# A change to a kernel

A Trainium2 kernel in Tile. Each change is traced through the code before it is run; then its result is given, and at the end why.

## The inputs

From the reference program:

~~~python
D_MODEL = 1024
BATCH = 1
SEQ = 512
DEPTH = 1
HEAD_DIM = 64
SSD_HEADS = 16
SSD_GROUPS = 2
SSD_STATE = 128
SSD_CONV = 4
SSD_CHUNK = 128
SSD_WIDTH = SSD_HEADS * HEAD_DIM
SSD_BC_WIDTH = SSD_GROUPS * SSD_STATE
SSD_XBC_WIDTH = SSD_WIDTH + 2 * SSD_BC_WIDTH
FOX_HEADS = 16
FOX_WIDTH = FOX_HEADS * HEAD_DIM
Q_BLOCK = 128
MIX_WIDTH = SSD_WIDTH + FOX_WIDTH
D_FF = 2816
FFN_CONV = 3
NORM_EPS = 1e-6
Z_END = SSD_WIDTH
XBC_END = Z_END + SSD_XBC_WIDTH
DT_END = XBC_END + SSD_HEADS
Q_END = DT_END + FOX_WIDTH
K_END = Q_END + FOX_WIDTH
V_END = K_END + FOX_WIDTH
IN_COLS = V_END + FOX_HEADS
PLE_DIM = 256
EPS = 1e-6
RET_HEADS = 4
RET_DK = 128
RET_DV = 128
RET_CHUNK = 128
SWA_HEADS = 8
SWA_KV_HEADS = 2
SWA_GROUP = SWA_HEADS // SWA_KV_HEADS
SWA_HD = 64
WINDOW = 128
N_GROUPS = 4
EXPERTS_PER_GROUP = 8
N_EXPERTS = N_GROUPS * EXPERTS_PER_GROUP
EXPERT_FF = 256
TOP_K = 2
RET_QK = RET_HEADS * RET_DK
RET_V = RET_HEADS * RET_DV
SWA_Q = SWA_HEADS * SWA_HD
def setup_inputs(seed=0):
    out = dict(first_inputs(seed))
    for name, value in second_inputs(seed + 1).items():
        if name != "x":
            out[name + "_2"] = value
    return out
def setup_inputs(seed=0):
    import zlib
    import numpy as np
    out = dict(_drawn_inputs(seed))
    spreads = {}
    factors = {'fox_q_norm_w': 6.348,
     'fox_k_norm_w': 5.681,
     'ffn_conv_b': 2.714,
     'mix_norm_g_2': 3.065,
     'ret_gn_g_2': 5.331,
     'ret_gn_b_2': 5.211,
     'q_norm_g_2': 8.0,
     'k_norm_g_2': 6.74,
     'attn_sinks_2': 115.165,
     'ffn_norm_g_2': 2.806,
     'b_router_group_2': 18.085,
     'b_router_expert_2': 6.475,
     'ple_gate_norm_g_2': 38.424,
     'ple_norm_g_2': 125.081}
    for name, (base, spread) in spreads.items():
        noise = np.random.default_rng([zlib.crc32(name.encode()), seed]).standard_normal(out[name].shape)
        drawn = base * np.exp(spread * noise) if base else spread * noise
        out[name] = jnp.asarray(drawn.astype(out[name].dtype))
    for name, factor in factors.items():
        out[name] = (out[name] * factor).astype(out[name].dtype)
    return out
~~~

## The kernel

This version passes the check below. Parts that the changes do not touch are left out, as marked.

~~~python
import math
from contextlib import ExitStack, contextmanager, nullcontext
import numpy as np
import concourse.bass as bass
import concourse.tile as tile
from concourse import mybir
F32 = mybir.dt.float32
F32R = mybir.dt.float32r
BF16 = mybir.dt.bfloat16
I32 = mybir.dt.int32
AF = mybir.ActivationFunctionType
OP = mybir.AluOpType
AX = mybir.AxisListType
PSUM = bass.MemoryType.PSUM
DRAM = bass.MemoryType.DRAM
T = 512
NT = 4
D = 1024
# ... lines 19 to 27 left out
N_EXP = 32
SLOTS = 64
RING = (2, 3)
EXTRA = (2, 2)
FFN_SPLIT = 1
RING2 = 15
# ... lines 34 to 39 stand in the diff
    return np.ascontiguousarray(w.reshape(k // 128, 128, f // 128, 128).transpose(2, 1, 0, 3).reshape(f // 128, 128, k))
def _tiles_b(w, n=256):
    k, f = w.shape
    return np.ascontiguousarray(w.reshape(k // 128, 128, f // n, n).transpose(2, 1, 0, 3).reshape(f // n, 128, k // 128 * n))
def _constants():
# ... lines 45 to 67 left out
    return off, np.ascontiguousarray(np.concatenate([np.asarray(v, np.float32) for v in c.values()], axis=1))
CONST_OFF, CONST = _constants()
COLS_OFF, ROWS_OFF = {}, {}
def _pack(parts, off):
# ... lines 72 to 75 left out
    return np.ascontiguousarray(np.concatenate([v for _, v in parts], axis=1))
def _prepare(inp):
    g = {k: np.asarray(v) for k, v in inp.items()}
    a = {}
    a["x"] = g["x"].reshape(T, D)
    w = g["w_in"][0]
    dtf = np.concatenate([w[:, DT0:DT0 + 16], w[:, F0:F0 + 16]], axis=1)
# ... lines 83 to 85 left out
    a["wqkv"] = np.stack([_tiles_b(w[:, o:o + 1024]) for o in (Q0, K0, V0)], axis=1)
    a["wout"] = _tiles_b(g["w_out"][0])
    up = _tiles_a(g["w_up"][0])
    a["wup"] = np.stack([up[:FF_TILES], up[FF_TILES:]], axis=1)
    a["wdown"] = np.stack([_tiles_b(g["w_down"][0][h * 1408:(h + 1) * 1408]) for h in range(2)])
    w2 = g["w_in_2"][0]
    a["w2a"] = _tiles_a(np.concatenate([w2[:, RQ0:RV0], w2[:, RG0:SQ0], w2[:, GR0:]], axis=1))
    a["w2b"] = _tiles_b(np.concatenate([w2[:, RV0:RG0], w2[:, SQ0:GR0]], axis=1))
# ... lines 94 to 97 left out
    gap = np.zeros((D, 4), np.float32)
    a["wr"] = _tiles_b(np.concatenate([g["w_router_group_2"][0], gap, g["w_router_expert_2"][0]], axis=1), 40)[0]
    gu = np.concatenate([g["w_exp_gate_2"][0], g["w_exp_up_2"][0]], axis=2)
    a["wgu"] = gu.reshape(N_EXP, KB, 128, 512).transpose(0, 2, 1, 3).reshape(N_EXP, 128, KB * 512)
    a["wdn"] = g["w_exp_down_2"][0].reshape(N_EXP, 2, 128, 1024).transpose(0, 2, 1, 3).reshape(N_EXP, 128, 2048)
    a["wpleg"] = _tiles_b(g["w_ple_gate_2"][0], 512)
    a["wple"] = g["w_ple_2"][0].reshape(2, 128, 1024)
    a["pT"] = g["p_2"][0, 0].T.reshape(2, 128, 512).transpose(1, 0, 2).reshape(128, 1024)
    cw = np.concatenate([g["ssd_conv_w"][0], g["ssd_conv_b"][0][None]], axis=0)
    cw = cw.reshape(5, 12, 128)[:, XBC_ORDER].transpose(2, 1, 0).reshape(128, 60)
    fw = np.concatenate([g["ffn_conv_w"][0], g["ffn_conv_b"][0][None]], axis=0)
    fw = fw.reshape(4, 2, FF_TILES, 128).transpose(3, 2, 1, 0).reshape(128, FF_TILES * 8)
    two = lambda v: np.concatenate([v, v])[:, None]
    a["cols"] = _pack([
# ... lines 112 to 114 left out
        ("gng", g["ret_gn_g_2"][0].reshape(4, 128).T), ("gnb", g["ret_gn_b_2"][0].reshape(4, 128).T),
        ("n_ffn2", g["ffn_norm_g_2"][0].reshape(KB, 128).T),
        ("n_pleg", g["ple_gate_norm_g_2"][0].reshape(KB, 128).T),
    ], COLS_OFF)
    rows = [
# ... lines 120 to 126 left out
    a["rows"] = _pack([(k, v[None]) for k, v in rows], ROWS_OFF)
# ... lines 128 to 138 left out
class Chip:
    def __init__(self, tc, ctx, a, dbg=None):
# ... lines 141 to 143 left out
        self.const = ctx.enter_context(tc.tile_pool(name="const", bufs=1))
# ... lines 145 to 147 left out
        self.small = ctx.enter_context(tc.tile_pool(name="small", bufs=2))
        self.psum = ctx.enter_context(tc.tile_pool(name="psum", bufs=1, space=PSUM))
        self.dram = ctx.enter_context(tc.tile_pool(name="dram", bufs=1, space=DRAM))
# ... lines 151 to 155 left out
    def aux(self):
        return self.psum.tile([128, 512], F32, name=self.name("aux"), tag="aux", bufs=4)
    def sm(self, shape, dt=F32, tag=None, bufs=None, pool=None):
        return (pool or self.small).tile(shape, dt, name=self.name(tag), tag=tag, bufs=bufs)
    def split(self, hi, lo, src, engines="sv"):
        nc = self.nc
        if engines[0] == "s":
            nc.scalar.activation(hi, src, AF.Copy)
        else:
            nc.vector.tensor_copy(hi, src)
        (nc.vector if engines[1] == "v" else nc.gpsimd).tensor_tensor(lo, src, hi.bitcast(F32), op=OP.subtract)
    def weights(self, src, engines=None):
        cols = src.shape[-1]
        return self.split_weights(self.fetch(src), engines, cols)
    def fetch(self, src, queue=None):
        raw = self.raw()
        (queue or self.nc.sync).dma_start(raw[:, :src.shape[-1]], src)
# ... lines 173 to 198 left out
    def proj_a(self, xt, src, eat):
        k = src.shape[-1] // 128
        ps = self.acc()
        w = self.weights(src)
        for kb in range(k):
            c = slice(kb * 128, kb * 128 + 128)
            self.mm3(ps, (w[0][:, c], w[1][:, c]), (xt[0][:, kb, :], xt[1][:, kb, :]), kb == 0, kb == k - 1)
        eat(ps)
    def proj_halves(self, xt, srcs, eat):
        ws = [self.weights(src) for src in srcs]
# ... lines 209 to 218 left out
    def proj_b(self, xt, src, eat, n=256):
        k = src.shape[-1] // n
        per = 1024 // n
# ... lines 222 to 227 left out
        per = 1024 // n
# ... lines 229 to 264 left out
        v.tensor_scalar(t.bitcast(I32), ms.bitcast(I32), 1, None, op0=OP.logical_shift_right)
# ... lines 266 to 281 left out
    def transpose(self, out, src, rows=128):
# ... lines 283 to 306 left out
    def columns(self):
# ... lines 308 to 310 left out
        self.rows = self.const.tile([128, 108], F32, name="rows")
# ... lines 312 to 320 left out
def first_mixer(c, xt, zraws):
    tc, nc, a = c.tc, c.nc, c.a
    v, s, pe = nc.vector, nc.scalar, nc.tensor
    xpool = c.tc.alloc_tile_pool(name="x", bufs=1, side="right")
# ... lines 325 to 336 left out
    for kb in range(KB):
# ... lines 338 to 367 left out
    v.scalar_tensor_tensor(gate[:, :, 0:16], dt, -1.0, ea[:, None, :].to_broadcast([128, NT, 16]),
                           op0=OP.mult, op1=OP.mult)
    acs = zp.tile([128, NT, 16], F32, name="acs")
    ps = c.aux()
# ... lines 372 to 374 left out
    sums = c.dram.tile([2, 16, T], F32, name="sums")
    for i in range(2):
        ps = c.aux()
        for t in range(NT):
            if i == 0:
                pe.matmul(ps[:16, t * 128:t * 128 + 128], gate[:, t, 0:16], c.tri, start=True, stop=True)
            else:
                pe.matmul(ps[:16, t * 128:], gate[:, t, 16:32], c.triones[:, :T - t * 128], start=t == 0, stop=t == NT - 1)
        r = c.sm([16, T], tag="sumrow", pool=sp)
# ... lines 384 to 387 left out
    with tc.tile_pool(name="ssd", bufs=1) as p:
        nrow = c.row("n_ssd", p)
        for g in range(2):
# ... lines 391 to 394 left out
            def conv(ps, i):
                cv = lambda k: c.col("conv", (6 * g + i) * 5 + k)
                y = p.tile([128, T], F32, name=c.name("cv"), tag="cv", bufs=3)
                s.activation(y, ps, AF.Identity, bias=cv(4), scale=cv(3))
                for k in (2, 1, 0):
                    sh = 3 - k
                    v.scalar_tensor_tensor(y[:, sh:], ps[:, :T - sh], cv(k), y[:, sh:], op0=OP.mult, op1=OP.add)
                if i < 4:
                    o = p.tile([128, T], F32, name=c.name("xst"), tag="xst", bufs=2)
                else:
                    o = bc[i - 4] = p.tile([128, T], F32, name=c.name("bc"), tag=f"bc{i}", bufs=1)
                s.activation(o, y, AF.Silu)
                if i < 5:
                    pt = c.aux()
# ... lines 409 to 419 left out
            hs = slice(8 * g, 8 * g + 8)
            x4 = xs.rearrange("p t (h d) -> p t h d", h=8)
            bb = lambda ap: ap[:, :, None].to_broadcast([128, 8, 64])
            def outputs(t, de, xd, e, state):
                py = c.aux()
                for h in range(8):
                    pe.matmul(py[:, h * 64:h * 64 + 64], de[:, h], xd[:, h], start=True, stop=True)
# ... lines 427 to 430 left out
                if t:
                    po = c.aux()
# ... lines 433 to 440 left out
                pt = c.aux()
# ... lines 442 to 445 left out
            for t in range(NT):
                tb = slice(t * 128, t * 128 + 128)
                ab = p.tile([128, 8, 128], F32, name=c.name("ab"), tag="ab", bufs=2)
                nc.sync.dma_start(ab, sums[0, hs, tb][None].to_broadcast([128, 8, 128]))
                at = acs[:, t, hs]
                e = c.sm([128, 3, 8], tag="ssde")
                v.tensor_tensor(e[:, 0], ab[:, :, 127], at, op=OP.subtract)
                v.tensor_copy(e[:, 1], ab[:, :, 127])
                v.tensor_copy(e[:, 2], at)
                s.activation(e, e, AF.Exp)
                de = p.tile([128, 8, 128], F32, name=c.name("de"), tag="de", bufs=2)
                for h in range(8):
                    v.tensor_scalar(de[:, h], ab[:, h], at[:, h:h + 1], 0.0, op0=OP.subtract, op1=OP.min)
                s.activation(de, de, AF.Exp)
                pc = c.aux()
                pe.matmul(pc[:, :128], bm[:, tb], cm[:, tb], start=True, stop=True)
                cb = p.tile([128, 128], F32, name=c.name("cb"), tag="cb", bufs=2)
                v.tensor_tensor(cb, pc[:, :128], c.tri, op=OP.mult)
                v.tensor_tensor(de, de, cb[:, None, :].to_broadcast([128, 8, 128]), op=OP.mult)
                x3 = x4[:, t]
                xd = p.tile([128, 8, 64], F32, name=c.name("xd"), tag="xd", bufs=2)
                nc.gpsimd.tensor_tensor(xd, x3, bb(dt[:, t, hs]), op=OP.mult)
                pending.append((t, de, xd, e, state))
                if t < NT - 1:
                    xe = p.tile([128, 8, 64], F32, name=c.name("xe"), tag="xe", bufs=1)
                    nc.gpsimd.tensor_tensor(xe, xd, bb(e[:, 0]), op=OP.mult)
                    pst = c.aux()
# ... lines 473 to 487 left out
    mixf = mixf_pool.tile([128, KB, T], F32, name="mixf")
# ... lines 489 to 491 left out
    with tc.tile_pool(name="fox", bufs=1) as p:
        offs = [0, 128, 384, 768]
        def scores(qs, kd, kl, ncum):
# ... lines 495 to 497 left out
            for t in range(NT):
                n = 128 * (t + 1)
                tb = slice(t * 128, t * 128 + 128)
                sc = c.aux()
# ... lines 502 to 504 left out
                ns = p.tile([128, T], F32, name=c.name("ns"), tag="ns", bufs=3)
# ... lines 506 to 513 left out
        def values(pb, vv, out):
            po = c.aux()
            ptile = [p.tile([128, 1280], F32R, name=c.name("pT"), tag=f"pT{k}", bufs=2) for k in range(2)]
            pos = 0
            for js in ((0,), (1,), (2, 3)):
                pt = c.aux()
# ... lines 520 to 531 left out
                                  ptile[k][:, st:st + n], start=j == 0 and k == 0, stop=j == NT - 1 and k == 1)
            tmp = p.tile([64, T], F32, name=c.name("ot"), tag="ot", bufs=1)
            s.activation(tmp, po[64:128], AF.Copy)
            v.tensor_tensor(out, po[0:64], tmp, op=OP.add)
        kls = [[p.tile([128, T], F32R, name=c.name("kl")) for _ in range(n)] for n in (1, 2)]
        for i in range(2):
# ... lines 538 to 543 stand in the diff
                r = fin.tile([128, NT, 4, 64], F32, name=c.name("qk"), tag=f"qk{i}", bufs=2)
                ss = c.sm([128, NT, 4], tag="qss")
                def eat(tp, ps):
                    ps4 = ps.rearrange("p t (h d) -> p t h d", h=4)
                    sq = fin.tile([128, 2, 4, 64], F32, name=c.name("sq"), tag="sq", bufs=1)
                    s.activation(sq, ps4, AF.Square)
                    s.activation(r[:, 2 * tp:2 * tp + 2], ps4, AF.Copy)
                    v.tensor_reduce(ss[:, 2 * tp:2 * tp + 2], sq, axis=AX.X, op=OP.add)
                c.proj_b(xt, a["wqkv"][hg, i], eat)
                rs = c.rsqrt(ss.rearrange("p t h -> p (t h)"), 1.0 / 64, "qr")
                r3 = r.rearrange("p t h d -> p (t h) d")
                v.tensor_tensor(r3, r3, rs[:, :, None].to_broadcast([128, 16, 64]), op=OP.mult)
                qk.append(r)
            vv = fin.tile([128, NT, 4, 2, 64], F32R, name=c.name("v"), tag="v", bufs=2)
            def eat_v(tp, ps):
                ps4 = ps.rearrange("p t (h d) -> p t h d", h=4)
                t2 = slice(2 * tp, 2 * tp + 2)
# ... lines 561 to 566 stand in the diff
                for ps, src in ((pq, qk[0]), (pk, qk[1])):
                    for t in range(NT):
                        c.transpose(ps[:, t * 128:t * 128 + 128],
                                    src[:, t, 2 * pr:2 * pr + 2].rearrange("p h d -> p (h d)"))
                qs = [p.tile([128, T], F32R, name=c.name("qs"), tag=f"qs{i}", bufs=2) for i in range(2)]
                kd = [p.tile([128, T], F32R, name=c.name("kd"), tag=f"kd{i}", bufs=2) for i in range(2)]
                kl = [k[pr % len(k)] for k in kls]
                kn = c.col("kn")
                for i in range(2):
                    hi, lo = slice(64 * i, 64 * i + 64), slice(64 - 64 * i, 128 - 64 * i)
# ... lines 577 to 581 left out
                for i in range(2):
                    pb = scores(qs[i], kd[i], kl[i], ncum[:, i])
                    pending.append((pb, vv[:, :, 2 * pr + i], mixf[64 * i:64 * i + 64, 2 * hg + pr, :]))
# ... lines 585 to 594 left out
def add_product(c, x, xt, src, done=None):
    for n in range(2):
        c.proj_b(xt, src(n), residual(c, x, n))
# ... lines 598 to 602 left out
    c.proj_bt(xt, [src(2), src(3)], eat)
# ... lines 604 to 609 left out
def resplit(c, xt, src, kbs):
    for kb in kbs:
        c.split(xt[0][:, kb, :], xt[1][:, kb, :], src[:, kb, :])
class Norm:
    def __init__(self, c, x, xt, w, work, tag="xn", bufs=3):
        self.c, self.x, self.xt, self.w = c, x, xt, w
        self.scratch = lambda: c.sm([128, D], tag=tag, bufs=bufs, pool=work)
# ... lines 617 to 620 left out
def ffn(c, x, xt, follow):
    tc, nc, a = c.tc, c.nc, c.a
    v, s = nc.vector, nc.scalar
    extra = c.more_ring(*EXTRA)
    ring = (extra, *EXTRA)
    more = c.more_ring(0, FFN_SPLIT, beside=[ring])
    with tc.tile_pool(name="ffn", bufs=1) as p:
        for half in range(2):
            act = [p.tile([128, FF_HALF, T], F32R, name=c.name("act" + k), tag="act" + k, bufs=1) for k in "hl"]
            def conv(ps, i, j):
                cv = lambda k: c.col("ffconv", (2 * i + j) * 4 + k)
                y = p.tile([128, T], F32, name=c.name("fcv"), tag=f"fcv{j}", bufs=3)
                s.activation(y, ps, AF.Identity, bias=cv(3), scale=cv(2))
                for k in (1, 0):
                    sh = 2 - k
                    v.scalar_tensor_tensor(y[:, sh:], ps[:, :T - sh], cv(k), y[:, sh:], op0=OP.mult, op1=OP.add)
# ... lines 637 to 657 left out
    return norm.xt, extra
def second_mixer(c, x, xt, xtp, xpool, extra):
    tc, nc, a = c.tc, c.nc, c.a
    v, s, pe = nc.vector, nc.scalar, nc.tensor
    p0 = tc.alloc_tile_pool(name="mix2", bufs=1)
    xd = c.dram.tile([NT, 128, D], F32, name="xd")
    for t in range(NT):
        nc.scalar.dma_start(xd[t], x[t])
# ... lines 666 to 672 left out
    xr = p0.tile([128, 4, T], F32, name="xr")
    with tc.tile_pool(name="ret", bufs=1) as p:
        qT = p.tile([128, 4, T], F32, name="rqT")
        kT = p.tile([128, 4, T], F32, name="rkT")
        rv = p.tile([128, NT, 512], F32, name="rv")
        rg = p.tile([128, 4, T], F32, name="rg")
# ... lines 679 to 689 left out
        hb = [slice(h * 128, h * 128 + 128) for h in range(4)]
        def inside(t):
            tb = slice(t * 128, t * 128 + 128)
            ps = c.aux()
# ... lines 694 to 698 left out
        def after(t, state):
            tb = slice(t * 128, t * 128 + 128)
            pk = c.aux()
# ... lines 702 to 704 left out
            v.tensor_tensor(kz, pk.rearrange("p (h d) -> p h d", h=4),
                            rzeta[:, :, None].to_broadcast([128, 4, 128]), op=OP.mult)
            pst = c.aux()
# ... lines 708 to 712 left out
            else:
                for h in range(4):
                    v.scalar_tensor_tensor(new[:, hb[h]], state[:, hb[h]], float(gam[h]), pst[:, hb[h]],
                                           op0=OP.mult, op1=OP.add)
            return new
        def outputs(t, sc, state):
            tb = slice(t * 128, t * 128 + 128)
            py = c.aux()
# ... lines 721 to 736 left out
            pt = c.aux()
# ... lines 738 to 754 left out
    with tc.tile_pool(name="swa", bufs=1) as p:
# ... lines 756 to 776 left out
        for src, ss, n, tg in ((kk, kss, 8, "kr"), (q, qss, 32, "qr2")):
# ... lines 778 to 790 left out
        for g in range(2):
            src = slice(64 * g, 64 * g + 64)
# ... lines 793 to 798 left out
        for pr in range(4):
            pq = c.aux()
            for t in range(NT):
                c.transpose(pq[:, t * 128:t * 128 + 128], q[:, t, 2 * pr:2 * pr + 2].rearrange("p h d -> p (h d)"))
            for i in range(2):
                hi, lo = slice(64 * i, 64 * i + 64), slice(64 - 64 * i, 128 - 64 * i)
                o = p.tile([128, T], F32R, name=f"sqs{2 * pr + i}")
# ... lines 806 to 809 left out
        def values(t, g, pb, nb):
            po = c.aux()
            for b in range(nb):
                pt = c.aux()
# ... lines 814 to 826 left out
        for t in range(NT):
            tb = slice(t * 128, t * 128 + 128)
            nk = 256 if t else 128
            k0 = (t - 1) * 128 if t else 0
            for g in range(2):
# ... lines 832 to 836 left out
                for hh in range(4):
                    h = 4 * g + hh
                    sc = c.aux()
# ... lines 840 to 861 left out
    def gate_s(f):
        gs[f] = gp.tile([128, T], F32, name=c.name("gs"), tag="gs", bufs=4)
        c.proj_a(xt, a["w2a"][20 + f], lambda ps: s.activation(gs[f], ps, AF.Sigmoid))
    with tc.tile_pool(name="merge", bufs=1) as p:
# ... lines 866 to 869 left out
        xr2, xs2 = ([p.tile([128, 4, T], F32R, name=n + k) for k in "hl"] for n in ("xr2", "xs2"))
        resplit(c, xr2, xr, range(4))
        resplit(c, xs2, xs, range(4))
        for i in range(KB // 2):
            w = c.weights(a["w_ret_o_2"][i])
            for j in range(2):
                f = 2 * i + j
                ps = c.acc()
                for kb in range(4):
                    o = slice(j * 512 + kb * 128, j * 512 + kb * 128 + 128)
                    c.mm3(ps, (w[0][:, o], w[1][:, o]), (xr2[0][:, kb, :], xr2[1][:, kb, :]), kb == 0, kb == 3)
                v.tensor_tensor(gsum[:, f], gsum[:, f], ps, op=OP.mult)
        for i in range(KB // 2):
            w = c.weights(a["w_swa_o_2"][i])
            for j in range(2):
# ... lines 885 to 888 left out
                for kb in range(4):
                    o = slice(j * 512 + kb * 128, j * 512 + kb * 128 + 128)
# ... lines 891 to 898 left out
    c.less_ring(extra)
    xpool = tc.alloc_tile_pool(name="x2", bufs=1, side="right")
    x = residual_tiles(c, xpool)
    for t in range(NT):
        nc.sync.dma_start(x[t], xd[t])
    routing = Routing(c, x)
    for n in range(2):
        c.proj_b(xt, a["wout2"][n], residual(c, x, n))
    routing.last(xt, [a["wout2"][n] for n in (2, 3)])
    return xpool, x, routing, pled
class Chunks:
# ... lines 910 to 913 left out
    def tile(self, dt=F32):
        pool, tag, n = self.rings[self.n % len(self.rings)]
        self.n += 1
        return pool.tile([128, 1024], dt, name=self.c.name("wc"), tag=tag, bufs=n)
    def fetch(self, src, queue=None):
        w = self.tile()
        (queue or self.c.nc.sync).dma_start(w, src)
        return w
class Pair:
    def __init__(self, c, p, rows, chunks, wgu, wdn):
# ... lines 924 to 927 left out
        self.rows = rows.tile([64 * self.n, D], F32, name=c.name("ye"), tag="ye", bufs=2)
    def half(self, i):
        return slice(64 * i, 64 * i + 64)
# ... lines 931 to 933 left out
        for kb in range(KB):
# ... lines 935 to 940 left out
    def turn(self):
        c, p, r = self.c, self.p, 64 * self.n
        pt = c.aux()
# ... lines 944 to 947 left out
    def down(self):
        c, r = self.c, 64 * self.n
        ps = [c.acc() for _ in range(2)]
        for j in range(2):
            for n in range(2):
                for i in range(self.n):
                    c.nc.tensor.matmul(ps[n][self.half(i)], self.hT[:, j, self.half(i)],
                                       self.wd[j][i][:, n * 512:n * 512 + 512], start=j == 0, stop=j == 1)
        c.nc.scalar.activation(self.rows[:, :512], ps[0][:r], AF.Copy)
        c.nc.vector.tensor_copy(self.rows[:, 512:], ps[1][:r])
        return self.rows
def overflow(c, x, routing, slot, wt, extra, pled, out):
    tc, nc, a = c.tc, c.nc, c.a
    v, s, pe = nc.vector, nc.scalar, nc.tensor
    iota = routing.cst[:, :256]
    rounds = nc.values_load(extra[0:1, 0:1], min_val=0, max_val=T // SLOTS - 1,
                            skip_runtime_bounds_check_because="the count of tokens bounds it")
    some = nc.values_load(extra[0:1, 1:2], min_val=0, max_val=1, skip_runtime_bounds_check_because="0 or 1")
    wgu, wdn = a["wgu"].rearrange("e p c -> (e p) c"), a["wdn"].rearrange("e p c -> (e p) c")
    with tc.For_i(0, some, 1):
        ring = c.more_ring(2, 5)
        p = tc.alloc_tile_pool(name="over", bufs=1)
        rel = p.tile([128, 2, NT], F32, name="rel")
        v.tensor_scalar(rel, slot, float(N_EXP * SLOTS), None, op0=OP.subtract)
        hf = [_hf_tile(c, routing.p, t) for t in range(NT)]
# ... lines 973 to 979 stand in the diff
        more_rounds(c, p, ring, x, hf, rel, wt, iota, wgu, wdn, rounds)
        xt = BlockTiles(c, routing.p)
        ple = p.tile([128, NT, D], F32, name="ople")
        r = []
        for t in range(NT):
            nc.sync.dma_start(ple[:, t], pled[t])
            xn = c.sm([128, D], tag="x3n", bufs=1, pool=p)
            ss = c.sm([128, 1], tag="nss")
            s.activation(xn, x[t], AF.Square, accum_out=ss)
            r.append(c.rsqrt(ss, 1.0 / D, f"or{t}"))
            c.to_xt(x[t], xt(t))
        for n in range(2):
            w = [gate_weights(c, c.fetch(a["wpleg"][n][:, i * 1024:i * 1024 + 1024]), i) for i in range(4)]
            for t in range(NT):
# ... lines 994 to 996 left out
                ns = slice(n * 512, n * 512 + 512)
# ... lines 998 to 1000 left out
def more_rounds(c, p, ring, x, hf, rel, wt, iota, wgu, wdn, rounds):
# ... lines 1002 to 1006 left out
    with tc.For_i(0, rounds * N_EXP * SLOTS, N_EXP * SLOTS) as r:
        with tc.For_i(0, N_EXP, 1) as e:
            ohe = p.tile([128, NT, SLOTS], F32R, name="ohe")
            ohw = p.tile([SLOTS, NT, 128], F32, name="ohw")
            for t in range(NT):
                o = p.tile([128, 2, SLOTS], F32, name="ohe0")
                for k in range(2):
                    v.tensor_scalar(o[:, k], iota[:, :SLOTS], rel[:, k, t:t + 1], None, op0=OP.is_equal)
# ... lines 1015 to 1018 left out
                ps = c.aux()
                c.transpose(ps[:SLOTS, :128], o[:, 0])
                s.copy(ohw[:, t], ps[:SLOTS, :128])
            v.tensor_scalar(rel, rel, float(SLOTS), None, op0=OP.subtract)
            xg = p.tile([128, KB, SLOTS], F32, name="xge")
            for kb in range(KB):
                ps = c.aux()
                for t in range(NT):
                    for k in range(2):
                        pe.matmul(ps[:, :SLOTS], hf[t][:, k, kb * 128:kb * 128 + 128], ohe[:, t],
                                  start=t == 0 and k == 0, stop=t == NT - 1 and k == 1)
                s.copy(xg[:, kb], ps[:, :SLOTS])
            rows = bass.ds(e * 128, 128)
            ex = Pair(c, p, p, chunks, [wgu[rows]], [wdn[rows]])
            ex.up(lambda kb, i: xg[:, kb])
            ex.turn()
            y = ex.down()
            for t in range(NT):
                for n in range(2):
                    ps = c.acc()
                    ns = slice(n * 512, n * 512 + 512)
                    pe.matmul(ps, ohw[:, t], y[:, ns], start=True, stop=True)
                    v.tensor_tensor(x[t][:, ns], x[t][:, ns], ps, op=OP.add)
def _hf_tile(c, p, t):
    return p.tile([128, 2, D], F32R, name=c.name("hf"), tag=f"hf{t}", bufs=1)
# ... lines 1044 to 1051 left out
class Routing:
    def __init__(self, c, x):
# ... lines 1054 to 1058 left out
        self.rp = rp = tc.alloc_tile_pool(name="route", bufs=1, side="right")
# ... lines 1060 to 1064 left out
        nc.sync.dma_start(self.wr, a["wr"].rearrange("p (k e) -> p k e", k=KB))
        v.tensor_tensor(self.wr, self.wr, c.col("n_ffn2", 0, KB)[:, :, None].to_broadcast([128, KB, 40]), op=OP.mult)
        self.rb = rp.tile([128, 40], F32, name="rb40")
        v.memset(self.rb[:, 4:8], NEG)
        v.tensor_copy(self.rb[:, 0:4], c.srow("rb")[:, 0:4])
# ... lines 1070 to 1076 stand in the diff
        v.memset(self.onesb, 1.0)
        self.m = [self.sm([NT, 5], f"m{k}") for k in range(2)]
        self.o = [self.sm([NT, 5, 8], f"o{k}") for k in range(2)]
        self.oh = self.sm([2, NT, 4, 8], "oh")
        self.both = self.sm([NT, 32], "rboth", BF16)
        self.slot = c.small.tile([128, 2, NT], F32, name="slot", bufs=1)
    def sm(self, shape, tag, dt=F32):
        return self.rp.tile([128] + shape, dt, name=self.c.name(tag), tag=tag)
    def last(self, xt, srcs):
        c, x = self.c, self.x
        pe, v, s = c.nc.tensor, c.nc.vector, c.nc.scalar
        ws = [[self.split_chunk(c, src[:, k * 1024:k * 1024 + 1024], src is srcs[-1] and k) for k in range(2)] for src in srcs]
        hT, acc = {}, {}
        def turn(t, q):
            if t not in hT:
                hT[t] = self.rp.tile([128, KB, 128], F32, name=c.name("hT"), tag="hT", bufs=2)
            ps = c.aux()
# ... lines 1094 to 1098 left out
        def logits(t, kbs=range(KB)):
            if kbs[0] == 0:
                self.pl[t] = c.aux()[:, :40]
# ... lines 1102 to 1114 left out
        with self.c.tc.manual_schedule(engines={mybir.EngineType.PE, mybir.EngineType.Activation}):
# ... lines 1116 to 1148 left out
            self.rank((0, 1))
            square(3, 1)
            turn(3, 4)
            logits(3, rest)
            self.choose((3,))
# ... lines 1154 to 1161 stand in the diff
        h, l = (self.ring.tile([128, 1024], F32R, name=c.name("wc"), tag="wc", bufs=RING2) for _ in "hl")
        c.split(h, l, c.fetch(src))
        return h, l
    def choose(self, ts):
        c, v = self.c, self.c.nc.vector
        n, tt = len(ts), slice(ts[0], ts[-1] + 1)
        rs = c.rsqrt(self.ss[:, 1, tt], 1.0 / D, f"rr{ts[0]}", self.rp, self.ss[:, 0, tt])
# ... lines 1169 to 1174 left out
        def top(k, vals):
            m, o = self.m[k][:, tt], self.o[k][:, tt]
            v.tensor_reduce(m, vals, axis=AX.X, op=OP.max)
            v.tensor_tensor(o, vals, m[:, :, :, None].to_broadcast([128, n, 5, 8]), op=OP.is_ge)
            i = sm([5, 8], "ti")
            flat = lambda x: x.rearrange("p t g e -> p (t g) e")
            v.scalar_tensor_tensor(flat(i), eidx[:, None, :8].to_broadcast([128, 5 * n, 8]), 64.0, flat(o),
                                   op0=OP.subtract, op1=OP.mult)
            im = sm([5], "tm")
            v.tensor_reduce(im, i, axis=AX.X, op=OP.min)
            v.tensor_tensor(o, i, im[:, :, :, None].to_broadcast([128, n, 5, 8]), op=OP.is_equal)
# ... lines 1186 to 1190 left out
        group = o[0][:, :, 0, 0:4, None].to_broadcast([128, n, 4, 8])
# ... lines 1192 to 1196 left out
        v.tensor_tensor(tmp, oh, eidx[:, None, None, :].to_broadcast([128, 2, n, 32]), op=OP.mult)
        v.tensor_reduce(self.ee[ts[0]], tmp, axis=AX.X, op=OP.add)
    def rank(self, ts):
        c, n, tt = self.c, len(ts), slice(ts[0], ts[-1] + 1)
        v, pe = c.nc.vector, c.nc.tensor
        ps = c.aux()[:, :n * 32].rearrange("p (t e) -> p t e", t=n)
        for i, t in enumerate(ts):
            for t2 in range(t):
                pe.matmul(ps[:, i], self.onesb, self.both[:, t2], start=t2 == 0, stop=False)
            pe.matmul(ps[:, i], self.strib, self.both[:, t], start=t == 0, stop=True)
        tmp, oh = self.sm([2, n, 32], f"rtmp1{n}"), self.oh[:, :, tt].rearrange("p k t g e -> p k t (g e)")
        rk, ri = (self.sm([2, n], f"{k}{n}", dt) for k, dt in (("rrk", F32), ("rri", I32)))
        v.tensor_tensor(tmp, ps[:, None].to_broadcast([128, 2, n, 32]), oh, op=OP.mult)
        v.tensor_reduce(rk, tmp, axis=AX.X, op=OP.add)
        v.tensor_copy(ri, rk)
        slot = self.slot[:, :, tt]
        v.scalar_tensor_tensor(slot, self.ee[ts[0]], float(SLOTS), rk, op0=OP.mult, op1=OP.add)
        v.tensor_scalar(ri, ri, 6, None, op0=OP.logical_shift_right)
        v.scalar_tensor_tensor(slot, ri, float((N_EXP - 1) * SLOTS), slot, op0=OP.mult, op1=OP.add)
    def scale(self, t):
        if t < SPLIT:
            self.halve(t)
        else:
            self.xn[t] = self.rp.tile([128, D], F32, name=self.c.name("xn"), tag="xn", bufs=NT - SPLIT)
# ... lines 1221 to 1225 left out
def experts(c, x, routing, xtp, pled, out):
    tc, nc, a = c.tc, c.nc, c.a
    v, s, pe = nc.vector, nc.scalar, nc.tensor
    p, rp, hf, slot, both = routing.p, routing.rp, routing.hf, routing.slot, routing.both
    iota = routing.cst[:, :256]
# ... lines 1231 to 1234 left out
    def onehot(oq, t, s4):
        o = op.tile([128, 256], F32, name=c.name("oht"), tag="oht", bufs=1)
        v.tensor_scalar(o, iota, s4[:, 0, t:t + 1], None, op0=OP.is_equal)
        return v.scalar_tensor_tensor(oq[:, t], iota, s4[:, 1, t:t + 1], o, op0=OP.is_equal, op1=OP.add)
    def gather(ps, oq, kbs, ts, whole=()):
        for j, kb in enumerate(kbs):
            ks = slice(kb * 128, kb * 128 + 128)
            for t in ts:
                start, stop = t == 0 and j == 0, t == NT - 1 and j == 1
                if t in whole:
                    pe.matmul(ps[:, j], routing.xn[t][:, ks], oq[:, t].bitcast(F32), start=start, stop=stop)
# ... lines 1246 to 1252 left out
    for t in range(NT):
        onehot(oq, t, slot)
    whole = range(SPLIT, NT)
    for t in range(NT):
        for kb in range(0, KB, 2):
# ... lines 1258 to 1261 left out
    moe, p0 = p, tc.alloc_tile_pool(name="exp0", bufs=1)
    chunks = Chunks(c)
    chunks.add(routing.ring, "wc", RING2)
# ... lines 1265 to 1267 left out
    def slots4(q):
        s4 = c.sm([128, 2, NT], tag="s4")
        v.tensor_scalar(s4, slot, float(256 * q), None, op0=OP.subtract)
# ... lines 1271 to 1279 left out
    def dispatch(oq, xg, kb, ps=None):
        if ps is None:
            ps = part(c.aux())
            gather(ps, oq, (kb, kb + 1), range(NT))
        for j in range(2):
            xk, pk, g = xg[:, kb + j], ps[:, j].rearrange("p (e n) -> p e n", e=4), c.col("n_ffn2", kb + j)
            if kb % 4:
                s.activation(xk, pk, AF.Copy, scale=g)
# ... lines 1288 to 1293 stand in the diff
        for t in range(NT):
            o = [p.tile([128, 128], F32, name=c.name("ohw"), tag=tag, bufs=1) for tag in ("ohw", "ohw2")]
            for k in range(2):
                v.tensor_scalar(o[k], iota[:, 128:], s4[:, k, t:t + 1], wt[:, k, t:t + 1], op0=OP.is_equal, op1=OP.mult)
            v.tensor_tensor(o[0], o[0], o[1], op=OP.add)
            ps = c.aux()
            c.transpose(ps[:, :128], o[0])
            v.tensor_scalar(oT[:, t * 128:t * 128 + 128], ps[:, :128], 0.0, None, op0=OP.is_gt)
            v.tensor_reduce(sums[:, t:t + 1], ps[:, :128], axis=AX.X, op=OP.add)
        v.tensor_reduce(w, sums, axis=AX.X, op=OP.add)
    def tail():
        y = last.rows
        xt = BlockTiles(c, moe)
        junk = op.tile([128, D], F32, name="junk", tag="ohq", bufs=1)
# ... lines 1308 to 1312 left out
        def half(n):
            ns = slice(n * 512, n * 512 + 512)
            s.activation(yh[:, ns], y[:, ns], AF.Copy, scale=ws)
            v.scalar_tensor_tensor(yl[:, ns], y[:, ns], ws, yh[:, ns].bitcast(F32), op0=OP.mult, op1=OP.subtract)
        def pair(t):
            pairs[t] = []
            for n in range(2):
                ps = c.aux()
# ... lines 1321 to 1330 left out
        def end(t):
            for n, ps in enumerate(pairs[t]):
                ns = slice(n * 512, n * 512 + 512)
# ... lines 1334 to 1336 left out
        def squares(ts):
# ... lines 1338 to 1340 left out
            rs = c.rsqrt(ss, 1.0 / D, "gr")
            r.update({t: rs[:, i:i + 1] for i, t in enumerate(ts)})
        def logits(t, n, between=lambda: None):
            ps = c.aux() if n else c.acc()
            gate(c, ps, xt(t), w[4 * n:4 * n + 4], between)
            return ps
        def eat(ps, t, o, n=512, eng=None):
            ns = slice(o, o + n)
# ... lines 1349 to 1353 left out
        last.turn()
        split(0)
        last.down()
# ... lines 1357 to 1402 left out
    for kb in range(0, KB, 2):
# ... lines 1404 to 1406 left out
    for t in whole:
        routing.halve(t)
    sm, (m1, m2) = routing.sm, routing.m
    pr5 = sm([NT, 5, 8], "pr5")
    v.tensor_tensor(pr5, routing.lg, m1[:, :, :, None].to_broadcast([128, NT, 5, 8]), op=OP.subtract)
    s.activation(pr5, pr5, AF.Exp)
    p1, p2 = sm([NT, 5], "p1"), sm([NT, 5], "p2")
    v.tensor_reduce(p1, pr5, axis=AX.X, op=OP.add)
# ... lines 1415 to 1419 left out
    for k, m in enumerate((p1, p2)):
        v.tensor_tensor(sel[:, k], m[:, :, 1:], routing.o[0][:, :, 0, 0:4], op=OP.mult)
    v.tensor_reduce(pk, sel, axis=AX.X, op=OP.add)
    den = sm([NT], "rden")
    v.tensor_tensor(den, pk[:, 0], pk[:, 1], op=OP.add)
    v.reciprocal(den, den)
    v.tensor_tensor(den, den, p1[:, :, 0], op=OP.mult)
    wt = c.small.tile([128, 2, NT], F32, name="wt", bufs=1)
    sloti = c.small.tile([128, 2, NT], I32, name="sloti", bufs=1)
    v.tensor_tensor(wt, pk, den[:, None, :].to_broadcast([128, 2, NT]), op=OP.mult)
# ... lines 1430 to 1435 stand in the diff
    extra = p.tile([128, 2], I32, name="extra")
    v.tensor_copy(extra[:, 0:1], cmax)
    v.tensor_scalar(extra[:, 0:1], extra[:, 0:1], 6, None, op0=OP.logical_shift_right)
    v.tensor_scalar(extra[:, 0:1], extra[:, 0:1], -1, None, op0=OP.add)
    v.tensor_scalar(extra[:, 1:2], extra[:, 0:1], 1, None, op0=OP.min)
# ... lines 1441 to 1451 stand in the diff
    p = tc.alloc_tile_pool(name="exp", bufs=1)
    ring4 = tc.alloc_tile_pool(name="ring4", bufs=1)
    chunks.add(ring4, "wc", RING4)
    with tc.manual_schedule(engines={mybir.EngineType.PE}):
        for e in range(0, N_EXP, 2):
# ... lines 1457 to 1459 left out
            last = Pair(c, p0, p, chunks, [a["wgu"][e + i] for i in range(2)], [a["wdn"][e + i] for i in range(2)])
            last.up(lambda kb, i: cur[1][:, kb, e4 + i])
            if q < 7:
                dispatch(*nxt, 2 * e4)
            if e == 28:
                late, yh, yl = (chunks.tile(F32R) for _ in range(3))
                ws = p.tile([128, 1], F32, name="wslot")
                turned(late[:, :T], ws)
            if e < COMBINED:
# ... lines 1469 to 1475 stand in the diff
                yg = [_hf_tile(c, moe, t).bitcast(F32) for t in range(NT)]
# ... lines 1477 to 1483 stand in the diff
        pool.release()
    routing.ring.release()
    overflow(c, x, routing, slot, wt, extra, pled, out)
    moe.release()
def ple_values(c, p):
    nc, a = c.nc, c.a
    v, s = nc.vector, nc.scalar
    pled = c.dram.tile([NT, 128, D], F32, name="pled")
# ... lines 1492 to 1494 left out
    for t in range(NT):
        tb = slice(t * 128, t * 128 + 128)
        o = p.tile([128, D], F32, name=c.name("ple"), tag="ple", bufs=2)
        sq = c.sm([128, 2], tag="pss")
        ss = c.sm([128, 1], tag="pss1")
        for n in range(2):
            ns = slice(n * 512, n * 512 + 512)
# ... lines 1502 to 1506 left out
        v.tensor_reduce(ss, sq, axis=AX.X, op=OP.add)
        r = c.rsqrt(ss, 1.0 / D, "pr")
# ... lines 1509 to 1512 left out
def gate_weights(c, raw, i, hl=None):
    h, l = hl or c.split_tiles()
    for j in range(2):
        o, g = slice(j * 512, j * 512 + 512), c.col("n_pleg", i % 4 * 2 + j)
# ... lines 1517 to 1519 left out
def gate(c, ps, xb, w, between=lambda: None, o=0, n=512):
    for kb in range(KB):
        if kb == KB // 2:
            between()
        wk, ns = w[kb // 2], slice(kb % 2 * 512 + o, kb % 2 * 512 + o + n)
# ... lines 1525 to 1531 left out
def emit(tc, a, out, dbg=None, stop=None):
    with ExitStack() as ctx:
# ... lines 1534 to 1537 left out
        for t in range(NT):
            xin.append(c.sm([128, D], tag="xin", bufs=NT, pool=x0))
# ... lines 1540 to 1546 left out
        xtp = tc.alloc_tile_pool(name="xt", bufs=1)
        xt = _xt_tiles(c, xtp, "xt")
        for t in range(NT):
            xn = c.sm([128, D], tag="xn", bufs=2, pool=x0)
# ... lines 1551 to 1555 left out
        for t in range(NT):
            tb = slice(t * 128, t * 128 + 128)
# ... lines 1558 to 1563 left out
        work = tc.alloc_tile_pool(name="norm", bufs=1, side="right")
        extra = c.more_ring(*EXTRA)
# ... lines 1566 to 1571 left out
        c.less_ring(extra)
# ... lines 1573 to 1575 left out
        xt, extra = ffn(c, x, norm.xt, lambda: Norm(c, x, _xt_tiles(c, xtp, "xt"), c.row("n_mix2", work), work))
# ... lines 1577 to 1579 left out
        xpool, x, routing, pled = second_mixer(c, x, xt, xtp, xpool, extra)
        for t in range(NT):
            c.dbg("x3", x[t], t)
        experts(c, x, routing, xtp, pled, out)
        xpool.release()
def kernel(**inputs):
# ... lines 1586 to 1591 left out
    out = nc.dram_tensor("out_0_dram", (T, D), F32, kind="ExternalOutput").ap()
# ... lines 1593 to 1595 left out
    return r.results[0]["out_0_dram"].reshape(1, T, D)
~~~

## The check

Each version is built for the chip and then run in the instruction-level simulator with its race detector on. The run must end, and the outputs must be finite and agree with the reference within bounds. A version can fail by a data race, a semaphore race, a deadlock, NaN or inf, wrong values, a read of memory that it has not written, or a refusal by the build. The simulator fills memory that was never written with NaN and refuses most reads of bytes that still belong to an earlier tile. Tile gives a tile its slot at its first write; tiles of one tag take their slots in the order in which the code first writes them, while other ready work may be reordered; a deadlock over slots is found when the kernel is built. The race detector takes semaphore waits and drains, with what follows from them, as order. Queue order serves between TensorE's matmuls and transposes, except in the row-tile case below; on another engine it does not order a compute instruction's write after an earlier compute instruction's read, whatever the distance. It also counts as data races, when nothing orders them, two engines on one PSUM bank and 32-partition quadrant, reads included; two matmuls from different row tiles of one tiling mode into one bank and quadrant; and two Pool instructions in which different Q7 cores both read or both write the same 16 partitions, the cores being counted from each operand's start partition. A wait on an engine's compute instruction covers its earlier compute instructions. Most reads of SBUF or PSUM bytes last written under another tensor's name are refused, padding included.

## Change 1, to the kernel above

~~~diff
--- before.py
+++ after.py
@@ -34,6 +34,7 @@
 RING3 = 3
 RING4 = 2
 SPLIT = 2
+FAR = 1 << 14
 COMBINED = 30
 def _tiles_a(w):
     k, f = w.shape
@@ -538,6 +539,8 @@
             for kl in kls[i]:
                 v.memset(kl[64 - 64 * i:128 - 64 * i].bitcast(F32), 0.0)
         pending = []
+        c.ydram = c.dram.tile([COMBINED * SLOTS, D], F32, name="ydram")
+        blocks = [(i, a["x"][i % T:i % T + 128]) for i in range(0, COMBINED * SLOTS, 128)]
         for hg in range(4):
             qk = []
             for i in range(2):
@@ -561,6 +564,8 @@
                 c.split(vv[:, t2, :, 0], vv[:, t2, :, 1], ps4)
             c.proj_b(xt, a["wqkv"][hg, 2], eat_v)
             for pr in range(2):
+                for i, rows in blocks[4 * hg + 2 * pr:4 * hg + 2 * pr + 2]:
+                    nc.gpsimd.dma_start(c.ydram[i:i + 128], rows)
                 ncum = fin.tile([128, 2, T], F32, name=c.name("ncum"), tag="ncum", bufs=2)
                 nc.sync.dma_start(ncum, sums[1, 4 * hg + 2 * pr:4 * hg + 2 * pr + 2][None].to_broadcast([128, 2, T]))
                 pq, pk = c.aux(), c.aux()
@@ -973,7 +978,7 @@
         w = c.row("n_ffn2", p)
         for t in range(NT):
             xi = c.sm([128, D], tag="x3", bufs=1, pool=p)
-            nc.sync.dma_start(xi, routing.xd[t])
+            nc.sync.dma_start(xi, routing.xd[t * 128:t * 128 + 128])
             xn = c.sm([128, D], tag="x3n", bufs=1, pool=p)
             c.normalize(xi, w, xn, xn)
             c.split(hf[t][:, 0], hf[t][:, 1], xn)
@@ -1070,7 +1075,7 @@
         v.tensor_copy(self.rb[:, 8:], c.srow("rb")[:, 4:])
         self.lg = self.sm([NT, 5, 8], "lg")
         self.pl, self.rs, self.xn, self.ee, self.ss = {}, {}, {}, {}, self.sm([2, NT], "rss")
-        self.xd = c.dram.tile([NT, 128, D], F32, name="x3d")
+        self.xd = c.dram.tile([T, D], F32, name="x3d")
         self.strib = p.tile([128, 128], BF16, name="strib")
         v.tensor_tensor(self.strib, c.tri, c.ident, op=OP.subtract)
         self.onesb = p.tile([128, 128], BF16, name="onesb")
@@ -1154,8 +1159,6 @@
             self.scale(3)
             self.rank((2,))
             self.rank((3,))
-        for t in range(NT):
-            s.dma_start(self.xd[t], x[t])
     def split_chunk(self, c, src, beside):
         if not beside:
             return c.weights(src)
@@ -1288,6 +1291,9 @@
             else:
                 r = v.tensor_scalar(xk, pk, g, None, op0=OP.mult)
         return r if kb % 4 == 0 else None
+    def scatter(out, at, src, n):
+        nc.gpsimd.indirect_dma_start(out=out[:, :], out_offset=bass.IndirectOffsetOnAxis(ap=at, axis=0), in_=src,
+                                     in_offset=None, bounds_check=n - 1, oob_is_err=False)
     def turned(oT, w):
         s4 = slots4(7)
         sums = p.tile([128, NT], F32, name="wsum")
@@ -1430,6 +1436,8 @@
     pc = c.aux()
     for t in range(NT):
         pe.matmul(pc[:, :32], routing.onesb, both[:, t], start=t == 0, stop=t == NT - 1)
+    routing.counts = op.tile([128, N_EXP], F32, name="counts")
+    v.tensor_copy(routing.counts, pc[:, :32])
     cmax = sm([1], "rcmax")
     v.tensor_reduce(cmax, pc[:, :32], axis=AX.X, op=OP.max)
     v.tensor_scalar(cmax, cmax, float(SLOTS - 1), None, op0=OP.add)
@@ -1441,11 +1449,31 @@
     c.dbg("slot", slot)
     c.dbg("wt", wt)
     rows = COMBINED * SLOTS
-    ydram = c.dram.tile([rows, D], F32, name="ydram")
+    ydram = c.ydram
     first = c.small.tile([128, 2, NT], F32, name="first", bufs=1)
     v.tensor_scalar(first, slot, float(rows), None, op0=OP.is_lt)
     v.tensor_tensor(first, first, wt, op=OP.mult)
-    v.tensor_scalar(sloti, slot, float(rows - 1), None, op0=OP.min)
+    v.tensor_copy(sloti, slot)
+    num, occ = (op.tile([128, N_EXP // 2], F32, name=k) for k in ("num", "occ"))
+    pn = c.aux()[:, :1]
+    pe.matmul(pn, routing.strib, routing.onesb[:, :1], start=True, stop=True)
+    v.tensor_copy(num[:, 0:1], pn)
+    counts = routing.counts.rearrange("p (e i) -> p i e", i=2)
+    for i in range(2):
+        h = slice(64 * i, 64 * i + 64)
+        v.tensor_scalar(occ[h], counts[h, i], float(64 * i), num[h, 0:1], op0=OP.add, op1=OP.is_gt)
+    v.tensor_scalar(num, iota[:, :N_EXP // 2], 128.0, num[:, 0:1], op0=OP.mult, op1=OP.add)
+    v.scalar_tensor_tensor(num, num, -float(FAR), occ, op0=OP.add, op1=OP.mult)
+    rowi = op.tile([128, N_EXP // 2], I32, name="rowi")
+    v.tensor_scalar(rowi, num, float(FAR), None, op0=OP.add)
+    xrow = op.tile([128, NT], F32, name="xrow")
+    v.tensor_scalar(xrow, iota[:, :NT], 128.0, pn, op0=OP.mult, op1=OP.add)
+    v.tensor_copy(occ[:, 0:1], extra[:, 1:2])
+    v.scalar_tensor_tensor(xrow, xrow, -float(FAR), occ[:, 0:1].to_broadcast([128, NT]), op0=OP.add, op1=OP.mult)
+    xrowi = op.tile([128, NT], I32, name="xrowi")
+    v.tensor_scalar(xrowi, xrow, float(FAR), None, op0=OP.add)
+    for t in range(NT):
+        scatter(routing.xd, xrowi[:, t:t + 1], x[t], T)
     nxt = onehots(1)
     later.close()
     rp.release()
@@ -1469,7 +1497,7 @@
                 last.turn()
                 if q < 7:
                     dispatch(*nxt, 2 * e4 + 2)
-                nc.scalar.dma_start(ydram[e * SLOTS:(e + 2) * SLOTS], last.down())
+                scatter(ydram, rowi[:, e // 2:e // 2 + 1], last.down(), rows)
             if e4 == 2:
                 cur = nxt
             if e + 2 == COMBINED:
@@ -1477,7 +1505,8 @@
                 for t in range(NT):
                     for k in range(2):
                         nc.gpsimd.indirect_dma_start(out=yg[t][:, k], out_offset=None, in_=ydram[:, :],
-                                                     in_offset=bass.IndirectOffsetOnAxis(ap=sloti[:, k, t:t + 1], axis=0))
+                                                     in_offset=bass.IndirectOffsetOnAxis(ap=sloti[:, k, t:t + 1], axis=0),
+                                                     bounds_check=rows - 1, oob_is_err=False)
     with tc.manual_schedule(engines={mybir.EngineType.PE, mybir.EngineType.Activation, mybir.EngineType.DVE, mybir.EngineType.Pool}):
         tail()
     for pool in (ring4, p, p0, ring3, op):
~~~

### Trace

1. The hunks in order.
   - `FAR = 1 << 14`, a constant.
   - In `first_mixer`: `c.ydram`, [1920, 1024] in DRAM, and `blocks`, 128-row pieces of `a["x"]`.
   - In the `pr` loop: GpSimd DMAs copy those pieces into `c.ydram`.
   - In `overflow`: `routing.xd` is read by row range instead of by index.
   - In `Routing.__init__`: `x3d` becomes [T, D].
   - In `last`: four ScalarE stores of `x[t]` to `xd` are removed.
   - In `experts`: a `scatter` helper, an indirect DMA with `bounds_check=n - 1, oob_is_err=False`.
   - `counts` is copied from the PSUM tile `pc`.
   - `sloti` loses its clip; new `num`, `occ`, `rowi`, `xrow`, `xrowi`, PSUM `pn`, and four scatters of `x[t]` into `xd`.
   - The store of `last.down()` becomes a scatter through `rowi`.
   - The gathers into `yg` get `bounds_check=rows - 1, oob_is_err=False`.

2. Does the fill reach all of `ydram`? `range(0, 1920, 128)` gives 15 blocks. First trip hg=0, pr=0 takes `blocks[0:2]`, rows 0 to 255. Middle trip hg=2, pr=0 takes `blocks[8:10]`, rows 1024 to 1279. Last trip hg=3, pr=1 takes `blocks[14:16]`, the single block at 1792, rows 1792 to 1919. Sources start at `i % T` in {0, 128, 256, 384}, inside `a["x"]`'s 512 rows. Every row is written once with finite values. The loop's `i` is rebound by `for i in range(2)` before its next use.

3. Does the index arithmetic name the right rows? `pn` is `strib`ᵀ times a ones column. `strib` is `c.tri` minus `c.ident`, the strict prefix operator that `rank` uses, so `pn[p] = p`. `c.tri`'s definition is left out, but `rank` needs this form. `counts[h, i]` holds the count of expert 2e+i. At i=0, p=10, count 40: 40 > 10, occupied. At i=1, p=100, count 30: 30+64=94 > 100 is false, empty. Then `num` = 128·j + p; an occupied entry becomes num − 16384 and then num again, an empty one becomes 0 and then 16384. Every value is an integer below 2^24, so fp32 is exact. For e=0 the rows are 0 to 127, for e=14 `rowi[:, 7]` gives 896 to 1023, for e=28 `rowi[:, 14]` gives 1792 to 1919. These agree with the old `e * SLOTS` store.

4. Operand legality of those vector lines. `num[h, 0:1]`, `counts[h, i]` and `occ[h]` start together at partition 0 or 64, so the quadrants agree. `pn` is an fp32 PSUM pointer scalar beside one SBUF tensor; the Trainium skill's PSUM page limits an instruction to one PSUM tensor input and says that pointer scalars do not count. `num` is written by an instruction whose scalar is its own column 0; a pointer scalar is a per-partition value converted on load, not a second stream. The matmul for `pn` has bf16 on both sides and one column in its own aux bank. The additions to `op` are some hundreds of bytes per partition at most, and `op` already holds [128, 1024] fp32 work.

5. Is `xd` complete when read? With `extra[:, 1]` = 1, `xrow` = 128·t + p, so all 512 rows are scattered. With 0, each index is 16384 and nothing lands, but the read sits under `tc.For_i(0, some, 1)` with the same flag and does not run. The removed block carried the order of `xd` after `x`; the new scatter reads `x[t]`, and Tile derives the edges from that read to the later writers of `x`. The residual adds of `tail` come after the scatters in the code. Nothing printed changes `x` between `last` and the scatter; `scale` and `halve` are partly left out. This place closes on those lines as far as printed.

6. Are several indirect writes to `ydram` ordered? Each one names `out[:, :]`, the whole tensor, as its destination, as does the gather's `in_=ydram[:, :]`. The block copies, the 15 scatters and the 8 gathers therefore overlap by access pattern and Tile puts semaphores between them. Within one scatter the valid indices are distinct, which the skill's DMA page demands of a scatter. `last.rows` has `bufs=2`, and its reuse waits for the DMA that reads it.

7. Now the gathers. Formerly `v.tensor_scalar(sloti, slot, float(rows - 1), None, op0=OP.min)` sent every index into 0 to 1919, so all 128 partitions of `yg[t][:, k]` were written. Now `v.tensor_copy(sloti, slot)` leaves slots of 1920 and above, and `bounds_check=rows - 1, oob_is_err=False` drops those rows. Which slots are that high? Experts 30 and 31 own 1920 to 2047. A rank of 64 gives `ri >> 6` = 1 and slot e·64 + 64 + 31·64 = 64e + 2048. So every token choosing expert 30 or 31, or overflowing any expert, is dropped by the gather.

8. Does such a token occur? 512 tokens times two choices make 1024 assignments. If none fell on experts 30 and 31, the other 30 would average 34, and the router biases, multiplied by 18.085 and 6.475, skew the spread. A seed that leaves both last experts empty and every other one at 64 or fewer is very unlikely. At least one partition of some `yg[t][:, k]` is left unwritten almost surely.

9. What lies in those bytes? `yg = [_hf_tile(c, moe, t).bitcast(F32) for t in range(NT)]` makes fresh tiles, with a fresh `c.name("hf")`, on tag `hf{t}` with `bufs=1`. They take the slots of `routing.hf`, last written as the split halves of the normalized tokens. The printed code runs from `yg` through the two `for` lines to the gather without a gap: no memset, no copy. The skipped rows stay with the older tile's name.

10. Does `first` save it? `first` = (slot < 1920)·`wt` is zero for those tokens, so finite stale values would be cancelled. That makes the arithmetic harmless, but a multiplication by zero still reads the bytes. The consumer lines in `tail` are left out; `first` per partition and token tile implies whole-tile reads. The check refuses most reads of bytes still belonging to an earlier tile. `ydram` was given a full fill before partial scatters; `yg` gets none before partial gathers.

11. Remaining places. If the simulator counted the gather's whole destination as written, zero weights would give the right result, and this is the main route to a pass. Deadlock finds no support: the new aux tile `pn` is read by `num` and `xrow` with no further aux allocation between. In ranking, the partial write of `yg` comes first and depends on data that is nearly certain. The forecast is a refused read of the older `hf` bytes when `tail` consumes `yg`.

Verdict before the run: it reads memory that it has not written, or goes out of bounds (chance of passing: 36 in 100).

### Result

The version passed the check. It also gave the right result on a Trainium2 chip.

## Why change 1 passed

A near version was refused by the build:

~~~text
ValueError: Not enough space for pool "route" with 24.90625 kb per partition, max_allocated=0 in MemoryType.SB. There was 24.8125 kb per partition left
  Pool allocated at kernel.py:1060
  line 1619, in kernel: emit(tc, aps, out)
  line 1558, in emit: with ExitStack() as ctx:
~~~

From that version to this one:

~~~diff
--- before.py
+++ after.py
@@ -540,4 +540,6 @@
                 v.memset(kl[64 - 64 * i:128 - 64 * i].bitcast(F32), 0.0)
         pending = []
+        c.ydram = c.dram.tile([COMBINED * SLOTS, D], F32, name="ydram")
+        blocks = [(i, a["x"][i % T:i % T + 128]) for i in range(0, COMBINED * SLOTS, 128)]
         for hg in range(4):
             qk = []
@@ -563,4 +565,6 @@
             c.proj_b(xt, a["wqkv"][hg, 2], eat_v)
             for pr in range(2):
+                for i, rows in blocks[4 * hg + 2 * pr:4 * hg + 2 * pr + 2]:
+                    nc.gpsimd.dma_start(c.ydram[i:i + 128], rows)
                 ncum = fin.tile([128, 2, T], F32, name=c.name("ncum"), tag="ncum", bufs=2)
                 nc.sync.dma_start(ncum, sums[1, 4 * hg + 2 * pr:4 * hg + 2 * pr + 2][None].to_broadcast([128, 2, T]))
@@ -1446,5 +1450,5 @@
     c.dbg("wt", wt)
     rows = COMBINED * SLOTS
-    ydram = c.dram.tile([rows, D], F32, name="ydram")
+    ydram = c.ydram
     first = c.small.tile([128, 2, NT], F32, name="first", bufs=1)
     v.tensor_scalar(first, slot, float(rows), None, op0=OP.is_lt)
@@ -1461,5 +1465,5 @@
     v.tensor_scalar(num, iota[:, :N_EXP // 2], 128.0, num[:, 0:1], op0=OP.mult, op1=OP.add)
     v.scalar_tensor_tensor(num, num, -float(FAR), occ, op0=OP.add, op1=OP.mult)
-    rowi = c.small.tile([128, N_EXP // 2], I32, name="rowi", bufs=1)
+    rowi = op.tile([128, N_EXP // 2], I32, name="rowi")
     v.tensor_scalar(rowi, num, float(FAR), None, op0=OP.add)
     xrow = op.tile([128, NT], F32, name="xrow")
@@ -1467,5 +1471,5 @@
     v.tensor_copy(occ[:, 0:1], extra[:, 1:2])
     v.scalar_tensor_tensor(xrow, xrow, -float(FAR), occ[:, 0:1].to_broadcast([128, NT]), op0=OP.add, op1=OP.mult)
-    xrowi = c.small.tile([128, NT], I32, name="xrowi", bufs=1)
+    xrowi = op.tile([128, NT], I32, name="xrowi")
     v.tensor_scalar(xrowi, xrow, float(FAR), None, op0=OP.add)
     for t in range(NT):
~~~

The lines that could most easily have broken the build are `rowi = op.tile(...)` and `xrowi = op.tile(...)`. The near version drew both from `c.small`, a pool entered in `Chip.__init__` that is still open when `second_mixer` creates the "route" pool. `rowi` takes 16 × 4 = 64 bytes and `xrowi` 4 × 4 = 16, which a 32-byte padding makes 32. That is 96 bytes. The message is short by 24.90625 − 24.8125 = 0.09375 kb, which is also 96 bytes. Drawn from `op`, a pool that `experts` uses and releases and whose creation is not printed, the two tiles no longer count against "route". On those figures "route" then fits with nothing to spare. The deciding rule is the message's: pools open together must fit in one partition.

The run-time risk is the gather. `sloti` is no longer clipped, and rows past `rows - 1` are dropped. `first` is zero for exactly those slots, since `is_lt` against `rows` matches the bound. The pass shows that the checker did not refuse the later read. Likely it counts the gather's whole destination as written, though no message says so. On the chip the stale bytes are likely the finite split halves of `routing.hf`, which a zero weight cancels. The correct chip run agrees with that.

The trace in hindsight. Step 9 went wrong: "The skipped rows stay with the older tile's name." It assumed that a gather with `oob_is_err=False` leaves the dropped partitions under the old tile's name. Nothing printed says how the checker marks them, and step 11 itself named the other reading as the main route to a pass. The printed code shows the pairing: `first` tests `slot < rows` and the gather's bound is `rows - 1`, so every dropped row has weight zero in `first` and the values come out right if the read is allowed and the stale bytes are finite. The rule that step 10 cites is the check's own and is true; the refusal that step 11 forecast rested on step 9's assumption, which made it a possibility and no more. Step 8's estimate of dropped tokens is plausible, but no run shows it.

Step 4 summed the growth of `op` only loosely: 128 + 64 + 64 + 64 + 32 + 32 = 384 bytes after padding. It did not ask which pools are open when "route" is created, which is the place where 96 bytes decided the build. Steps 2, 3, 5 and 6 fit the pass.

To carry over. When a change adds small tiles, check which pool holds them and which large pools are open during its whole life, adding padded bytes. When a gather drops out-of-bound rows, match its bound with the mask on its result, and treat how the checker marks the dropped rows as unknown unless a rule states it.
